# A change to a kernel

A Trainium2 kernel in raw Bass. Each change is traced through the code before it is run; then its result is given, and at the end why.

## The inputs

From the reference program:

~~~python
D_MODEL = 1024
BATCH = 1
SEQ = 256
DEPTH = 2
N_META = 16
N_A_LAYERS = DEPTH // 2
N_B_LAYERS = DEPTH - N_A_LAYERS
POOL_WINDOWS = (2, 4, 8, 16)
POOL_GROUP = D_MODEL // len(POOL_WINDOWS)
SB_HEADS = 16
SB_HEAD_DIM = D_MODEL // SB_HEADS
Q_BLOCK = 128
PEER_HEADS = 8
PEER_N_KEYS = 128
PEER_N_EXPERTS = PEER_N_KEYS * PEER_N_KEYS
PEER_TOPK = 16
PEER_QUERY_DIM = 256
PEER_HALF = PEER_QUERY_DIM // 2
PEER_CHUNK = 16
EPS = 1e-6
DEPTH_2 = 1
MEM_LEN = 256
MOBA_HEADS = 8
MOBA_HEAD_DIM = 64
MOBA_BLOCK = 256
MOBA_TOPK = 3
MOBA_Q_CHUNK = 32
RET_HEADS = 4
RET_QK_DIM = 128
RET_V_DIM = 128
RET_CHUNK = 128
ROPE_BASE = 10000.0
MEM_HEADS = 4
MEM_HEAD_DIM = 128
REL_BUCKETS = 32
REL_MAX_DIST = 2048
D_FF = 2816
CONV_WIDTH = 3
NEG_INF = -1e30
MOBA_W = MOBA_HEADS * MOBA_HEAD_DIM
RET_QK_W = RET_HEADS * RET_QK_DIM
RET_V_W = RET_HEADS * RET_V_DIM
MEM_W = MEM_HEADS * MEM_HEAD_DIM
IN_SPLIT_AT = tuple(int(s) for s in np.cumsum(IN_SIZES)[:-1])
D_IN = int(sum(IN_SIZES))
def setup_inputs(seed=0):
    out = dict(first_inputs(seed))
    for name, value in second_inputs(seed + 1).items():
        if name != "x":
            out[name + "_2"] = value
    return out
def setup_inputs(seed=0):
    import zlib
    import numpy as np
    out = dict(_drawn_inputs(seed))
    spreads = {}
    factors = {'kv_norm': 2.816,
     'k_norm': 5.648,
     'q_norm': 5.212,
     'g_mix_2': 4.879,
     'ret_gn_gain_2': 8.0,
     'g_mem_2': 8.0,
     'g_ffn_2': 14.77,
     'conv_b_2': 15.024,
     'g_final_2': 8.096,
     'rel_bias_2': 3.389}
    for name, (base, spread) in spreads.items():
        noise = np.random.default_rng([zlib.crc32(name.encode()), seed]).standard_normal(out[name].shape)
        drawn = base * np.exp(spread * noise) if base else spread * noise
        out[name] = jnp.asarray(drawn.astype(out[name].dtype))
    for name, factor in factors.items():
        out[name] = (out[name] * factor).astype(out[name].dtype)
    return out
~~~

## The kernel

This version passes the check below. Parts that the changes do not touch are left out, as marked.

~~~python
from contextlib import ExitStack
import numpy as np
import concourse.bass as bass
from concourse import mybir
D = 1024
SEQ = 256
META = 16
LTOK = SEQ + META
DC = D // 128
EPS = 1e-6
NEG = -1e30
EXPERTS = 128 * 128
PEER_H = 8
# ... lines 14 to 16 left out
RET_DK = 128
R = 6
NU = 6
# ... lines 20 to 25 left out
TILES = [(0, 128), (128, 128), (256, META)]
# ... lines 27 to 36 left out
ORDER = ["pool", "wq"] + FRONT + ["mem_k", "mem_v", "vr", "gr", "va", "qr", "kr", "qa", "ka", "qm",
# ... lines 38 to 41 left out
PLAN_PE = [dict(kv=5, v=7, k=19, q=31, qe=36, kt=38, qt=41, stick=43, o=68, oe=72, f1=76, wq=77, wqe=82, qr=83, sc=85,
                wq2=85, wqe2=90, qr2=91, sc2=93),
           dict(kv=5, v=7, k=12, q=17, qe=22, kt=24, qt=27, stick=29, o=67, oe=71, f1=75, wq=76, wqe=81, qr=82, sc=84,
                wq2=84, wqe2=89, qr2=90, sc2=92)]
PLAN_DVE = [dict(kv=4, xT=6, kd=33, kn=35, qd=38, qn=40, stick=44, o=69, f1=74, topk=87, topk2=107, end=126),
            dict(kv=4, xT=6, kd=18, kn=20, qd=24, qn=26, stick=30, o=68, f1=73, topk=86, topk2=106, end=126)]
PLAN_ACT = [dict(kv=4, v=20, k=32, ks=34, kt=40, q=38, qs=39, qt=42, stick=44, o=69, f1=74, wq=80, wqe=83, sc=86, wq2=88,
                 wqe2=91, sc2=94, topk=87, topk2=107, end=126),
            dict(kv=4, v=13, k=18, ks=19, kt=26, q=24, qs=25, qt=28, stick=30, o=68, f1=73, wq=79, wqe=82, sc=85, wq2=87,
                 wqe2=90, sc2=93, topk=86, topk2=106, end=126)]
# ... lines 52 to 61 stand in the diff
    return (5 * 2 * H * 4 + 6 + 5 * H * 3) / pick_steps(H)
LAG = 2
Y_AT = 3
META_ROWS_AT = 56
YR_AT = 4
V_BEHIND = 2
PAIRS = [(0, 1, 16, 0), (1, 3, 8, 16), (4, 4, 4, 40), (8, 8, 1, 56)]
COL = {}
_at = 0
for _name, _n in [("mix0", 8), ("mix1", 8), ("kvn", 8), ("gmix", 8), ("gmem", 8), ("gffn", 8),
# ... lines 72 to 74 left out
NCOL = _at
# ... lines 76 to 80 left out
NCST = _at
# ... lines 82 to 88 left out
def program(nc, xin, metain, units, cols, cst, cs2, poolm, bc_rows, peer_u, peer_v, mem, rel, out):
# ... lines 90 to 98 left out
    with ctx:
# ... lines 100 to 102 left out
        def S(name):
            if name not in sems:
                sems[name] = ctx.enter_context(nc.semaphore(name))
            return sems[name]
        h = sb("h", [128, 3, D])
        hn = sb("hn", [128, 3, D])
        xT = sb("xT", [128, DC, LTOK])
        colc = sb("colc", [128, NCOL])
        cstc = sb("cstc", [128, NCST])
# ... lines 112 to 114 left out
        bcF = sb("bcF", [128, D])
        hsum = sb("hsum", [128, 48])
        nmx = sb("nmx", [128, 16])
        def cc(name, n, p=128):
            return cstc[0:p, CST[name]:CST[name] + n]
        ident = cc("ident", 128)
        def gcol(name, i=0):
            return colc[:, COL[name] + i:COL[name] + i + 1]
# ... lines 123 to 132 left out
        a1 = sb("a1", [128, A1W])
        ug = a1[:, 0:NU * 1024].rearrange("p (n d) -> p n d", d=1024)
        vg = a1[:, NU * 1024:A1W].rearrange("p (n d) -> p n d", d=1024)
# ... lines 136 to 138 left out
        def take2(n, at=None):
# ... lines 140 to 170 left out
        firsts = sb("firsts", [128, 16])
# ... lines 172 to 174 left out
        poolP = a1[:, 0:4 * 3 * LTOK].rearrange("p (g s t) -> p g s t", g=4, s=3)
        bcP = a1[:, 4096:5120]
# ... lines 177 to 238 left out
        ps = ctx.enter_context(nc.psum_tensor("ps", [128, 8, 512], fp32))
        trev_d = nc.dram_tensor("trev_scratch", [8, 384], fp32, kind="Internal").ap()
        def ps2(b, p=128):
            return ps[0:p, b:b + 2, :].rearrange("p a n -> p (a n)")
# ... lines 243 to 246 left out
        U0, in_dram = {}, []
# ... lines 248 to 250 left out
            in_dram += range(start_of[whole][0] + off, start_of[whole][0] + off + n)
        KEYS0, KEYS1 = start_of["keys"][0], start_of["keysA"][0]
        apart = [k + m for k in (KEYS0, KEYS1, start_of["keysB"][0]) for m in range(2)]
        assert sorted(in_dram + apart) == list(range(N_UNITS))
# ... lines 255 to 261 stand in the diff
        ring_no = {n: i for i, n in enumerate(ring_units)}
        assert ring_no[U0["wqA"]] % 2 == ring_no[U0["wqB"]] % 2 == R % 2 == 0
        def weights(n, m=1):
            if n in KEPT:
                return kept[:, KEPT[n]:KEPT[n] + m, :]
            if n in early_at:
                return early_at[n].unsqueeze(1)
            return wring[:, ring_no[n] % R:ring_no[n] % R + m, :]
        def loaded(n):
            if n in KEPT:
                return S("kept"), 16 * len(set(KEPT.values()))
            if n in early_at:
                return (S("ahead0"), 32) if n < U0["wq"] else (S("ahead1"), 64) if n < U0["wq"] + 4 else (S("ahead2"), 64)
# ... lines 275 to 277 left out
        AT, n_ = {}, [0, 0, 0, 0]
# ... lines 279 to 302 left out
            return 16 + SLOTS <= n < 16 + 3 * SLOTS and (n - 16) % SLOTS < ACT_FROM and (n - 16) % SLOTS % 3 == 0
        pe_slots, dve_slots, act_slots = [0], [0], [0]
        for n in range(16 + 4 * SLOTS):
            pe_slots.append(pe_slots[-1] + (not on_dve(n)))
# ... lines 307 to 312 stand in the diff
        COL2 = {14: 21, 17: 22, 18: 23, 19: 24, 20: 25}
        def half(a):
            return slice(a * 512, (a + 1) * 512)
        block = ctx.enter_context(nc.Block())
        @block.sync
        def _(sp):
            poolD = poolm.rearrange("p (g s t) -> p g s t", g=4, s=3)
            sp.dma_start(h[:, 0, :], xin[0:128, :]).then_inc(S("ld_h"), 16)
# ... lines 321 to 334 stand in the diff
                    sp.dma_start(early[:, 0:128], cs2[:, CS2["flip"]:CS2["flip"] + 128]).then_inc(S("ld_e"), 16)
                    sp.dma_start(early[:, 128:896], cs2[:, CS2["bucket"]:NCS2]).then_inc(S("ld_e"), 16)
                    sp.dma_start(tsb[0:32, 0:8], rel).then_inc(S("ld_e"), 16)
                if n == SPLIT0 + R + AHEAD:
                    sp.wait_ge(S("w_used"), SPLIT0 + AHEAD)
                    sp.dma_start(late[:, 128:2688], cs2[:, CS2["cosq"]:CS2["bucket"]]).then_inc(S("ld_m"), 16)
                    sp.dma_start(bcG, bc_rows[3:4, 0:512].to_broadcast([128, 512])).then_inc(S("ld_m"), 16)
                if n == U0["in_z"]:
                    sp.dma_start(bcL, bc_rows[4:5, :].to_broadcast([128, D])).then_inc(S("ld_s"), 16)
                if n == U0["oA"]:
                    sp.wait_ge(S("turned"), AT["kvA"][3] + 2)
                    for m in range(2):
                        sp.dma_start(keys1[m], units[KEYS1 + m, :, :]).then_inc(S("ld_k"), 16)
                if n == U0["mem_k"]:
                    sp.wait_ge(S("eidx"), tk_number(1, 1, 4))
                    sp.dma_start(memx[:, :, :], mem.rearrange("(t p) d -> p t d", p=128)).then_inc(S("ld_mem"), 16)
                if n in early_at:
                    sp.dma_start(early_at[n], units[in_dram[n], :, :]).then_inc(loaded(n)[0], 16)
# ... lines 353 to 359 stand in the diff
                if i >= R:
                    sp.wait_ge(S("w_used"), ring_units[i - R] + 1)
                sp.dma_start(wring[:, i % R, :], units[in_dram[n], :, :]).then_inc(S(f"w{i % R}"), 16)
            for t in range(2):
                for a in range(2):
                    sp.wait_ge(S("fin"), 5 if t else a + 1)
                    sp.dma_start(out[t * 128:(t + 1) * 128, half(a)], hn[:, t, half(a)]).then_inc(S("stored"), 16)
            sp.wait_ge(S("stored"), 64)
# ... lines 368 to 370 left out
            def to(self, n):
                for k in range(self.n, min(int(n) - self.lag, SLOTS)):
                    self.slot(k)
                    self.n = k + 1
# ... lines 375 to 380 left out
        def _(g):
# ... lines 382 to 389 left out
                                     bass.IndirectOffsetOnAxis(ap=eidx[:, t, k:k + 1], axis=0))\
                    .then_inc(S(f"u{n % NU}"), 16)
            def row_v(t, k, n):
                if n >= NV and on_dve(n - NV):
# ... lines 394 to 401 stand in the diff
            for l in range(2):
                for t, base in gathers(l):
                    count = 16 if t == 2 else SLOTS
                    for k in range(count + V_BEHIND):
# ... lines 406 to 412 left out
        def _(pe):
            owed = {}
            def claim(*banks):
                for b in banks:
                    if b in owed:
                        pe.wait_ge(*owed.pop(b))
            def owe(sem, val, *banks):
                for b in banks:
                    owed[b] = (S(sem), val)
            unit_n = [0]
            def unit():
                n = unit_n[0]
                unit_n[0] += 1
                pe.wait_ge(*loaded(n))
                return weights(n)[:, 0, :]
            def used(ins):
                ins.then_inc(S("w_used"), 1)
            def transposes(tag, src, tiles, chunks=DC, tb=6):
                for n, t in enumerate(tiles):
                    P = TILES[t][1]
                    pe.wait_ge(S("x_ready"), AT[tag][2] + n + 1)
# ... lines 434 to 437 left out
                    last.then_inc(S("turned"), 1)
# ... lines 439 to 454 left out
            def cols_out(J, N, reader, banks, first=0, between=None, c0=0, x=xT):
                for j in range(J):
                    w = unit()
                    b = banks[j % len(banks)]
                    claim(b)
                    for c in range(DC):
                        last = nc.tensor.matmul(ps[:, b, 0:N], w[:, c * 128:(c + 1) * 128], x[:, c, c0:c0 + N],
                                                start=c == 0, stop=c == DC - 1)
                    used(last)
                    owe(reader, first + j + 1, b)
                    if between:
                        between(j + 1)
            def x_at(c, c0, P):
                return xT[:, c, c0:c0 + P]
            pe.wait_ge(S("zeroed"), 1)
# ... lines 470 to 506 stand in the diff
                    if t == 2:
                        used(last)
# ... lines 509 to 515 stand in the diff
                    nc.tensor.matmul(ps[0:P, b + j, :], zb[:, 0:P], zb[:, :], start=True, stop=False)
            def keep_warm(n, b):
                claim(b)
                for _ in range(n):
                    nc.tensor.matmul(ps[:, b, :], zb[:, 0:128], zb[:, :], start=True, stop=True)
            def turn_half(tag, t, tb, a, ready, done):
                claim(tb + a)
                pe.wait_ge(S("x_ready"), ready)
                for c in range(4):
                    last = nc.tensor.transpose(ps[:, tb + a, c * 128:(c + 1) * 128],
                                               hn[:, t, (4 * a + c) * 128:(4 * a + c + 1) * 128], ident)
                last.then_inc(S("turned"), 1)
                owe("turned_out", AT[tag][3] + done, tb + a)
# ... lines 529 to 541 left out
            def sums_end(t, m, b=6):
# ... lines 543 to 545 left out
                for j in range(2):
                    e = slice(j * 512, (j + 1) * 512)
# ... lines 548 to 553 left out
            def q_unit(w, j, a, b):
                for c in range(DC):
                    last = nc.tensor.matmul(ps[:, j % 2, a:b], w[:, c * 128:(c + 1) * 128], xT[:, c, a:b],
                                            start=c == 0, stop=c == DC - 1)
                return last
            def head_scores(hd, tiles):
# ... lines 560 to 572 stand in the diff
            def head_unit(j):
# ... lines 574 to 620 stand in the diff
            pe.wait_ge(S("x_row"), 2)
            for j in range(2):
                last = nc.tensor.matmul(ps[:, j, :], m_rep, hn[0:META, 2, half(j)], start=True, stop=True)
            last.then_inc(S("m_row"), 1)
            owe("dot", 16 + SLOTS, 0, 1)
            first.to(SLOTS + LAG)
            sums_end(0, 1)
            sums_begin(META, META_BANK)
            for k in range(16):
                sums_slot(META, k, m_base + k, 16 * ((m_base + k) // NV + 1), META_BANK)
            sums_end(2, 2, META_BANK)
            def front(i, bg):
# ... lines 633 to 644 left out
                def tok_turned(src, P, sem, val, done, reader, first, b=2):
# ... lines 646 to 659 left out
                def query_half(hf, stage, end, turn_at, score_at):
                    for m in range(4):
# ... lines 662 to 668 left out
                        last.then_inc(S("w_used"), 2)
# ... lines 670 to 678 left out
                    pe.wait_ge(S("ld_k"), 64)
# ... lines 680 to 689 left out
                pe.wait_ge(S("turned_out"), AT["kv" + X][3] + len(kvt))
# ... lines 691 to 713 left out
                pe.wait_ge(S("turned_out"), AT["f1" + X][3] + 1)
# ... lines 715 to 718 left out
            def stick(i, tick):
# ... lines 720 to 732 left out
                def after(p):
                    n = 8 * i + p
                    sp_ = t_of(p, nk * 256).rearrange("p (r k n) -> p r k n", r=2, k=nk)
                    pe.wait_ge(S("sp"), n + 1)
# ... lines 737 to 899 left out
            def ahead(i, t):
                n, u, b0 = SPLIT0 + i, i % 4, (0, 4)[i // 4]
# ... lines 902 to 931 left out
            def ret_scores(hd):
                b = 4 + hd % 2
                pe.wait_ge(S("rot"), 4 + hd + 1)
# ... lines 935 to 1008 left out
            for n in range(12):
# ... lines 1010 to 1019 left out
                if n == YR_AT:
                    for t, b in enumerate(YR_BANKS):
                        pe.wait_ge(S("x_ready"), AT["yr"][2] + t + 1)
# ... lines 1023 to 1027 left out
            def turn_merged(t):
                pe.wait_ge(S("x_ready"), AT["mg"][2] + t + 1)
# ... lines 1030 to 1077 left out
        def _(act):
# ... lines 1079 to 1083 left out
            def root(tag, ap):
                act.wait_ge(S("var_ready"), AT[tag][1] + 1)
# ... lines 1086 to 1088 left out
            def hh(t):
                return h[0:TILES[t][1], t, :]
            def t_out(tag, tiles, dst, scale=1.0, tb=6):
                for n, t in enumerate(tiles):
                    c0, P = TILES[t]
                    act.wait_ge(S("turned"), AT[tag][3] + n + 1)
                    nc.scalar.activation(dst(c0, P), ps2(tb).rearrange("p (c n) -> p c n", n=128)[:, :, 0:P],
                                         ACT.Copy, scale=scale).then_inc(S("turned_out"), 1)
            def tokens_ev(units_done, tiles, dst, sem, func=ACT.Copy, b0=0):
                act.wait_ge(S("w_used"), units_done)
                for n, t in enumerate(tiles):
                    nc.scalar.activation(dst(t), ps2(b0 + 2 * n, TILES[t][1]), func).then_inc(S(sem), 1)
            act.preload_act_table_set("sqrt_and_others")
            act.wait_ge(S("ld_h"), 32)
            act.wait_ge(S("zeroed"), 4)
            squares("n0", hh, hT, [0], 0)
            root("n0", rs[:, 0:2])
# ... lines 1106 to 1116 stand in the diff
                    .then_inc(S("gelu"), 1)
            def coef(t, k, n):
                c, p = slice(k % 8, k % 8 + 1), pe_slots[n]
                act.wait_ge(S("gelu"), n + 1)
                nc.scalar.activation(cga[:, c], gel[:, c], ACT.Copy, scale=gates[t][:, k:k + 1]).then_inc(S("cga"), 1)
                act.wait_ge(S("cga"), act_slots[n + 1])
                unit_mat, W = (cc("sel", 16), 16) if t == 2 else (ident, 128)
                if p >= ND:
                    act.wait_ge(S("vsum"), p + 1 - ND)
                nc.scalar.activation(diag[:, p % ND, 0:W], unit_mat, ACT.Copy, scale=cga[:, c]).then_inc(S("diag_a"), 1)
# ... lines 1127 to 1135 left out
            def x_row(t):
                nc.scalar.activation(ps2(4), hT(t), ACT.Copy).then_inc(S("x_row"), 1)
            def y_out(t, m):
                act.wait_ge(S("y_pe"), m)
                nc.scalar.activation(hh(t), ps2(META_BANK if t == 2 else 6, TILES[t][1]), ACT.Copy).then_inc(S("y"), 1)
            def gate_exps(l, t, h0=0):
                q = tk_number(l, t, h0)
                act.wait_ge(S("gx"), q)
                G = gates[t][:, 16 * h0:16 * (h0 + PICKS[q - 1][3])]
                nc.scalar.activation(G, G, ACT.Exp).then_inc(S("ge"), 1)
            def f0_root(tag, t):
                act.wait_ge(S("mix0_h"), t + 1)
                squares(tag, hh, hT, [t], 3 + t)
                root(tag, rs[:, 3 + t:4 + t])
            def f0_out(tag, t):
                t_out(tag, [t], lambda c0, P: xT[:, :, c0:c0 + P])
            def q_out(a, b, hd):
                nc.scalar.activation(qT0[:, 2 * hd % 4:2 * hd % 4 + 2, a:b], ps[:, 0:2, a:b], ACT.Copy)\
                    .then_inc(S("q0_ev"), 1)
            def scores_out(hd, tiles):
                e = slice(256 * hd, 256 * hd + 256)
                for t in tiles:
                    if t == 2:
                        nc.scalar.activation(s_meta[0:META, e], ps[0:META, 3, 0:256], ACT.Copy).then_inc(S("scM"), 1)
                        act.wait_ge(S("scM"), hd + 1)
                        act.dma_start(s_m[hd * META:(hd + 1) * META, :], s_meta[0:META, e]).then_inc(S("md"), 16)
# ... lines 1162 to 1201 stand in the diff
                todo.append((int(a + (b - a) * gate_share(H)), gate_exps, (0, t, h0)))
            for k, what, of in sorted(todo, key=lambda x: x[0]):
                first.to(k)
                what(*of)
            first.to(SLOTS)
            x_row(1)
# ... lines 1208 to 1211 left out
            def front(i, bg):
# ... lines 1213 to 1218 left out
                def rstd_64(sums, ln, n, done):
                    act.preload_act_table_set("natural_log_exp_and_others")
                    nc.scalar.activation(sums, sums, ACT.Ln, bias=eps[:, :], scale=1.0 / 64).then_inc(S(ln), 1)
                    act.wait_ge(S(ln), n)
                    nc.scalar.activation(sums, sums, ACT.Exp, scale=-0.5).then_inc(S(done), 1)
# ... lines 1224 to 1233 left out
                act.wait_ge(S("w_used"), U0["k" + X] + 8)
# ... lines 1235 to 1242 left out
                act.wait_ge(S("w_used"), U0["q" + X] + 8)
                nc.scalar.activation(kq_tok[2], ps2(0), ACT.Copy)
                nc.scalar.activation(kq_sq[2], ps2(0), ACT.Square).then_inc(S("q_raw"), 1)
# ... lines 1246 to 1249 left out
                for n, t in enumerate(kvt):
                    P, k0 = TILES[t][1], (256 if t == 2 else 128 * t)
                    act.wait_ge(S("kt_pe"), 2 * i + n + 1)
                    nc.scalar.activation(kT[:, :, k0:k0 + P], ps2((2, 0)[n]).rearrange("p (c n) -> p c n", n=128)[:, :, 0:P],
                                         ACT.Copy, scale=gcol("knorm")).then_inc(S("k_norm"), 1)
# ... lines 1255 to 1265 left out
                def query_raw(b):
                    act.wait_ge(S("w_used"), U0["wq" + X] + 4 * b + 4)
                    nc.scalar.activation(s_sb1[:, 512 * b:512 * b + 512], ps[:, b, :], ACT.Copy).then_inc(S("q1_raw"), 1)
# ... lines 1269 to 1290 left out
            def stick(i, tick):
# ... lines 1292 to 1304 left out
                def out_(p):
                    n = 8 * i + p
                    act.wait_ge(S("o_pe"), n + 1)
                    nc.scalar.activation(oT[:, p, :], ps[:, 3, 384:512], ACT.Copy).then_inc(S("o_ev"), 1)
# ... lines 1309 to 1330 left out
            def w_high(n):
                if SPLIT0 <= n < N_RING:
                    act.wait_ge(*loaded(n))
                    if n >= SPLIT0 + AHEAD:
                        act.wait_ge(S("w_used"), n + 1 - high_places(n))
                    nc.scalar.activation(high(n), weights(n)[:, 0, :], ACT.Copy).then_inc(S("w_high"), 1)
            def x_high(tag, t, c0=0, c1=DC, done=1):
                act.wait_ge(S("turned_out"), AT[tag][3] + done)
                nc.scalar.activation(xH[:, c0:c1, t * 128:(t + 1) * 128],
                                     xT[:, c0:c1, t * 128:(t + 1) * 128], ACT.Copy).then_inc(S("x_high"), 1)
# ... lines 1341 to 1344 left out
            def root_sum(tag, col):
                act.wait_ge(S("var_ready"), AT[tag][1] + 1)
# ... lines 1347 to 1354 left out
            for j in range(4):
                bg.to(SIDE["mem_k"] + 3 * (j + 1))
                act.wait_ge(S("w_used"), U0["mem_k"] + j + 1)
                nc.scalar.activation(kmT[:, j, :], ps[:, j % 2, 0:256], ACT.Copy).then_inc(S("km_ev"), 1)
            bg.to(SIDE["trev"])
            act.wait_ge(S("w_used"), U0["mem_v"] + 4)
            for t in range(2):
                nc.scalar.activation(vmem[:, t, :], ps[:, 2 + t, :], ACT.Copy).then_inc(S("vm_ev"), 1)
# ... lines 1363 to 1401 left out
            n0 = U0["qr"]
# ... lines 1403 to 1413 left out
            def soft_e(n):
# ... lines 1415 to 1418 left out
                if n < 8:
                    spans, src, scale = [(0, 128), (128, 384)], p_, 1.0
                else:
                    spans, src, scale = [(0, 256), (256, 512)], ps[:, n % 2, :], RET_DK ** -0.5
# ... lines 1423 to 1426 left out
            def soft_tev(n):
# ... lines 1428 to 1431 left out
                nc.scalar.activation(pw[:, n % 2, 512:512 + w_], ps[:, 2, 0:w_], ACT.Copy).then_inc(S("pt_ev"), 1)
            def soft_oev(n):
# ... lines 1434 to 1440 left out
                nc.scalar.activation(dst, ps[r, 4, 0:256], ACT.Copy).then_inc(S("y_high"), 1)
            n0 = U0["in_z"]
            soft_e(0)
            for n in range(12):
                w_high(n0 + 2 * n + 2)
                if n == 0:
                    act.wait_ge(S("var_ready"), AT["ry"][1] + 1)
                    nc.scalar.activation(tsb[:, 16:24], tsb[:, 16:24], ACT.Ln).then_inc(S("k_ln"), 1)
                    act.wait_ge(S("k_ln"), 3)
                    nc.scalar.activation(tsb[:, 16:24], tsb[:, 16:24], ACT.Exp, scale=-0.5).then_inc(S("std_ready"), 1)
# ... lines 1451 to 1462 left out
                if n % 2:
                    m = n // 2
                    act.wait_ge(S("w_used"), n0 + 4 * m + 4)
# ... lines 1466 to 1470 left out
            n0 = U0["br"]
# ... lines 1472 to 1477 left out
            def merged_high(t, a=None):
# ... lines 1479 to 1481 left out
                nc.scalar.activation(xH[:, cs, e], P2[:, cs, :], ACT.Copy).then_inc(S("x_high"), 1)
# ... lines 1483 to 1503 left out
            def a_high(j):
                act.wait_ge(S("a_T"), j + 1)
                nc.scalar.activation(aH[:, j, :], aT[:, j % 2, :], ACT.Copy).then_inc(S("a_high"), 1)
            n0 = U0["up"]
            for j in range(FFC):
                for k in range(2):
                    m = k * FFC + j
                    w_high(n0 + 2 * j + k + 2)
                    act.wait_ge(S("w_used"), n0 + 2 * j + k + 1)
                    if j >= 2:
                        act.wait_ge(S("a_T"), j - 1)
                    nc.scalar.activation(up_cv[:, j % 2, k, :], ps[:, (2 * j + k) % 6, 0:256], ACT.Identity,
                                         scale=gcol("convw", 88 + m), bias=gcol("convb", m)).then_inc(S("cv0"), 1)
# ... lines 1517 to 1532 left out
            nc.scalar.activation(hn[:, 1, half(0)], hn[:, 1, half(0)], ACT.Copy, scale=rs[:, 20:21]).then_inc(S("fin"), 1)
        @block.vector
        def _(dve):
# ... lines 1536 to 1543 left out
            def hh(t):
                return h[0:TILES[t][1], t, :]
            def rstd(tag, src, dst, n_wait, width):
                if n_wait:
                    dve.wait_ge(S("squared"), AT[tag][0] + n_wait)
                v.tensor_scalar(dst, src, 1.0 / width, EPS, ALU.mult, ALU.add).then_inc(S("var_ready"), 1)
                dve.wait_ge(S("std_ready"), AT[tag][1] + 1)
                link(v.reciprocal(dst, dst))
            def norm(tag, tiles, col, src=hh, gain=None, dst=hT):
                rstd(tag, ss[:, col:col + len(tiles)], rs[:, col:col + len(tiles)], len(tiles), D)
                for n, t in enumerate(tiles):
                    P = TILES[t][1]
                    r = rs[0:P, col + n:col + n + 1]
                    if gain is None:
                        i = v.tensor_scalar(dst(t), src(t), r, None, ALU.mult)
                    else:
                        i = v.scalar_tensor_tensor(hT(t), src(t), r, gain[0:P, :], ALU.mult, ALU.mult)
                    i.then_inc(S("x_ready"), 1)
            def t_out(tag, tiles, gain, free=None, tb=6, dst=xT):
                if free is not None:
                    dve.wait_ge(S("w_used"), free)
                for n, t in enumerate(tiles):
                    c0, P = TILES[t]
                    dve.wait_ge(S("turned"), AT[tag][3] + n + 1)
                    v.tensor_tensor(dst[:, :, c0:c0 + P], ps2(tb).rearrange("p (c n) -> p c n", n=128)[:, :, 0:P],
                                    gains(gain, P), ALU.mult).then_inc(S("turned_out"), 1)
            def add_h(units_done, sem, tiles):
                dve.wait_ge(S("w_used"), units_done)
                for n, t in enumerate(tiles):
                    v.tensor_tensor(hh(t), hh(t), ps2(2 * n, TILES[t][1]), ALU.add).then_inc(S(sem), 1)
            dve.wait_ge(S("zeroed"), 4)
            dve.wait_ge(S("ld_h"), 32)
            v.scalar_tensor_tensor(hT(2), hh(2), 1.0, hh(2), ALU.mult, ALU.mult, accum_out=ss[0:META, 1:2])\
# ... lines 1577 to 1586 stand in the diff
                w4 = weights(u)[:, 0, :].rearrange("p (g c d) -> p g c d", g=2, c=2)
# ... lines 1588 to 1604 stand in the diff
                e = slice(16 * h0, 16 * (h0 + H))
                e2 = slice(32 * h0, 32 * (h0 + H))
                scores_ = s_m if t == 2 else s_sb0[t] if l == 0 else s_sb1
                scores_ = scores_[:, 256 * h0:256 * (h0 + H)]
# ... lines 1609 to 1692 left out
                v.tensor_tensor(eidx[:, t, e], ia[:, e], ib[:, e], ALU.add).then_inc(S("eidx"), 1)
# ... lines 1694 to 1699 left out
            def dot(t, k, n):
                dve.wait_ge(S(f"u{n % NU}"), 16 * (n // NU + 1))
                if t < 2 and k == 0:
                    dve.wait_ge(S("x_row"), n // SLOTS + (2 if n >= SLOTS else 1))
# ... lines 1704 to 1738 left out
                return slot
            def flush(t, base, n):
                for k in (n - 2, n - 1):
                    coef(t, k, base + k, gates[t][:, k:k + 1])
# ... lines 1743 to 1748 stand in the diff
                if t == 2:
                    dve.wait_ge(S("md"), 16 * PEER_H)
                else:
                    dve.wait_ge(S("sc" + "AB"[t]), h0 + PICKS[tk_number(0, t, h0) - 1][3])
# ... lines 1753 to 1757 left out
            def front(i, bg):
# ... lines 1759 to 1764 left out
                def head_sums(sq, sem, val, cols):
                    dve.wait_ge(S(sem), val)
                    return v.tensor_reduce(hsum[0:sq.shape[0], cols], sq.rearrange("p (g e) -> p g e", e=64), AX, ALU.add)
                def heads_scaled(tok, cols, sem):
# ... lines 1769 to 1779 left out
                dve.wait_ge(S("w_used"), U0["wq"] + 16 if i == 0 else U0["wqA"] + 16)
                for n, t in enumerate(kvt):
                    P = TILES[t][1]
                    c0 = 128 if t == 2 else TILES[t][0]
                    dve.wait_ge(S("turned"), AT["kv" + X][3] + n + 1)
# ... lines 1785 to 1788 left out
                    last.then_inc(S("turned_out"), 1)
# ... lines 1790 to 1799 left out
                head_sums(kq_sq[2], "q_raw", i + 1, slice(32, 48)).then_inc(S("q_sum"), 1)
# ... lines 1801 to 1806 left out
                dve.wait_ge(S("w_used"), U0["o" + X] + 8)
                v.tensor_tensor(hh(i), hh(i), ps2(0), ALU.add).then_inc(S("wo_h"), 1)
# ... lines 1809 to 1815 left out
            def stick(i, tick):
# ... lines 1817 to 1819 left out
                def logits(p):
# ... lines 1821 to 1825 left out
                    v.scalar_tensor_tensor(z_.rearrange("p (r w) -> p r w", r=2), ps[:, 0:2, 0:W], 0.125, valid,
                                           ALU.mult, ALU.add).then_inc(S("z_sb"), 1)
                    dve.wait_ge(S("z_sb"), n + 1)
                    v.scalar_tensor_tensor(t_, z_, -1.0, z_, ALU.mult, ALU.min).then_inc(S("tmin"), 1)
                def softplus(p):
# ... lines 1831 to 1833 left out
                    v.scalar_tensor_tensor(t_, z_, 0.0, t_, ALU.max, ALU.add).then_inc(S("sp"), 1)
# ... lines 1835 to 1862 left out
            def x_low(t):
                e = slice(t * 128, (t + 1) * 128)
                dve.wait_ge(S("x_high"), 1)
                v.tensor_tensor(xL[:, :, e], xT[:, :, e], xH[:, :, e], ALU.subtract).then_inc(S("x_low"), 1)
# ... lines 1867 to 1873 left out
            dve.wait_ge(S("turned"), AT["nm"][3] + 2)
            v.tensor_tensor(pw[0:8, 0, 0:384], ps[0:8, 0, 0:384], cs2_("future", 0, 384)[0:8, :],
                            ALU.add).then_inc(S("trev_sb"), 1)
# ... lines 1877 to 1887 left out
            def mean_square(tag, col):
                dve.wait_ge(S("squared"), AT[tag][0] + 2)
                v.tensor_tensor(rs[:, col:col + 1], ss[:, col:col + 1], ss[:, COL2[col]:COL2[col] + 1], ALU.add)\
                    .then_inc(S("var_ready"), 1)
            def inverse(tag, col):
                dve.wait_ge(S("std_ready"), AT[tag][1] + 1)
                link(v.reciprocal(rs[:, col:col + 1], rs[:, col:col + 1]))
            def scaled_halves(t, col):
                for a in range(2):
                    v.tensor_scalar(hn[:, t, half(a)], h[:, t, half(a)], rs[:, col:col + 1], None, ALU.mult)\
                        .then_inc(S("x_ready"), 1)
            def t_out_half(tag, t, gain, tb, a, done):
                dve.wait_ge(S("turned"), AT[tag][3] + done)
                v.tensor_tensor(xT[:, 4 * a:4 * a + 4, t * 128:(t + 1) * 128],
                                ps[:, tb + a, :].rearrange("p (c n) -> p c n", n=128),
                                gains(gain, 128)[:, 4 * a:4 * a + 4, :], ALU.mult).then_inc(S("turned_out"), 1)
# ... lines 1904 to 1910 left out
            dve.wait_ge(S("squared"), AT["n2B"][0] + 1)
# ... lines 1912 to 1946 left out
            n0 = U0["qr"]
# ... lines 1948 to 2004 left out
            n0 = U0["in_z"]
# ... lines 2006 to 2031 left out
                        v.tensor_tensor(y4[:, t, :], y4[:, t, :], vtok[:, 2, t, :], ALU.mult).then_inc(S("x_ready"), 1)
            soft_y(11)
            n0 = U0["br"]
# ... lines 2035 to 2116 left out
            n0 = U0["up"]
# ... lines 2118 to 2166 left out
def _pack_units(a):
# ... lines 2168 to 2172 left out
    kv, wq = a["w_kv"], a["peer_wq"]
# ... lines 2174 to 2192 left out
def _constants():
# ... lines 2194 to 2201 left out
    cst = np.concatenate([np.asarray(x, f) for x in c1], axis=1)
# ... lines 2203 to 2208 left out
    scale = f(RET_DK ** -0.5)
    decay = np.zeros((128, 4, 384))
    for hd in range(4):
# ... lines 2212 to 2234 left out
    for s, (c0, P) in enumerate(TILES):
        poolm[0:P, :, s, :] = pool[:, c0:c0 + P, :].transpose(1, 0, 2)
    return cst, cs2, poolm.reshape(128, -1)
def kernel(**inputs):
# ... lines 2239 to 2241 left out
    cst, cs2, poolm = _constants()
# ... lines 2243 to 2258 left out
~~~

## The check

Each version is built for the chip and then run in the instruction-level simulator with its race detector on. The run must end, and the outputs must be finite and agree with the reference within bounds. A version can fail by a data race, a semaphore race, a deadlock, NaN or inf, wrong values, a read of memory that it has not written, or a refusal by the build. The simulator fills memory that was never written with NaN and refuses most reads of bytes that still belong to an earlier tile. The race detector takes semaphore waits and drains, with what follows from them, as order. Queue order serves between TensorE's matmuls and transposes, except in the row-tile case below; on another engine it does not order a compute instruction's write after an earlier compute instruction's read, whatever the distance. It also counts as data races, when nothing orders them, two engines on one PSUM bank and 32-partition quadrant, reads included; two matmuls from different row tiles of one tiling mode into one bank and quadrant; and two Pool instructions in which different Q7 cores both read or both write the same 16 partitions, the cores being counted from each operand's start partition. A wait on an engine's compute instruction covers its earlier compute instructions. Most reads of SBUF or PSUM bytes last written under another tensor's name are refused, padding included.

## Change 1, to the kernel above

~~~diff
--- before.py
+++ after.py
@@ -52,10 +52,9 @@
 ACT_FROM = 86
 PICKS = [(0, 0, 0, 1), (0, 0, 1, 1), (0, 0, 2, 2), (0, 0, 4, 2), (0, 0, 6, 2), (0, 2, 0, 1), (0, 1, 0, 4), (0, 1, 4, 4),
          (1, 0, 0, 4), (1, 0, 4, 4), (1, 1, 0, 4), (1, 1, 4, 4)]
-PICK_AT = {(0, 1): (4, 12), (0, 2): (17, 27), (0, 4): (33, 45), (0, 6): (49, 59), (2, 0): (58, 66), (1, 0): (66, 92), (1, 4): (92, 118)}
-HEAD_AT = {2: 0, 3: 7, 4: 15, 5: 23, 6: 31, 7: 39}
-WARM = 18
-POOL_LEAD = 3
+PICK_AT = {(0, 1): (4, 12), (0, 2): (18, 28), (0, 4): (33, 45), (0, 6): (49, 59), (2, 0): (58, 66), (1, 0): (66, 92), (1, 4): (92, 118)}
+HEAD_AT = {2: 4, 3: 9, 4: 16, 5: 23, 6: 31, 7: 39}
+WARM = 22
 def pick_steps(H):
     return 5 * 2 * H * 4 + 6 + 5 * H * 3 + 8 + 6 * 4 * H
 def gate_share(H):
@@ -255,7 +254,7 @@
         assert len(in_dram) == N_RING
         KEPT = {U0["wq" + x] + 12 + m: m for x in "AB" for m in range(4)}
         early_at = {U0["pool"] + m: vg[:, m, :] for m in range(2)}
-        early_at.update({U0["wq"] + m: vg[:, 2 + m, :] for m in range(4)})
+        early_at.update({U0["wq"] + m: vg[:, 4 + m, :] for m in range(4)})
         for m, place in enumerate([late[:, 2048:3072], late[:, 3072:4096], acc[:, :], a2[:, A2W - 1024:A2W]]):
             early_at[U0["wq"] + 10 + m] = place
         ring_units = [n for n in range(N_RING) if n not in KEPT and n not in early_at]
@@ -307,6 +306,8 @@
             dve_slots.append(dve_slots[-1] + on_dve(n))
             act_slots.append(act_slots[-1] + on_act(n))
         META_BANK = 2
+        POOL_BM = (2, 3, 4, 5, 6, 7, 2, 3)
+        MIX_BANKS = (0, 2, 0)
         Z_BANKS = [(3, 5), (6, 7)]
         YR_BANKS = (6, 7)
         X_PARTS = {"n2A": 0, "n2B": 1, "mg": 3, "n3": 6}
@@ -321,14 +322,15 @@
             sp.dma_start(h[0:META, 2, :], metain).then_inc(S("ld_h"), 16)
             sp.dma_start(poolP[:, :, 0, :], poolD[:, :, 0, :]).then_inc(S("ld_p"), 16)
             sp.dma_start(poolP[0:META, :, 2, :], poolD[0:META, :, 2, :]).then_inc(S("ld_p"), 16)
+            sp.dma_start(colc[:, :], cols).then_inc(S("ld_p"), 16)
             sp.dma_start(h[:, 1, :], xin[128:256, :]).then_inc(S("ld_xB"), 16)
             sp.dma_start(poolP[:, :, 1, 128:256], poolD[:, :, 1, 128:256]).then_inc(S("ld_xB"), 16)
-            sp.dma_start(cstc[:, :], cst).then_inc(S("ld_c"), 16)
-            sp.dma_start(colc[:, :], cols).then_inc(S("ld_c"), 16)
+            sp.dma_start(bcP, bc_rows[2:3, :].to_broadcast([128, D])).then_inc(S("ld_s"), 16)
             for n in range(N_RING):
-                if n == 2:
-                    sp.dma_start(bcP, bc_rows[2:3, :].to_broadcast([128, D])).then_inc(S("ld_s"), 16)
+                if n == U0["wq"]:
+                    sp.dma_start(cstc[:, :], cst).then_inc(S("ld_c"), 16)
                     sp.dma_start(bcF[:, :], bc_rows[0:1, :].to_broadcast([128, D])).then_inc(S("ld_f"), 16)
+                if n == U0["wq"] + 2:
                     for m in range(2):
                         sp.dma_start(keys0[:, m * 1024:(m + 1) * 1024], units[KEYS0 + m, :, :]).then_inc(S("ld_k"), 16)
                 if n == U0["wqA"]:
@@ -353,7 +355,7 @@
                     continue
                 if n in KEPT:
                     if n < U0["wqB"]:
-                        sp.wait_ge(S("sc0_pe"), PEER_H + 1)
+                        sp.wait_ge(S("sc0_pe"), PEER_H + 2)
                         sp.dma_start(weights(n)[:, 0, :], units[in_dram[n], :, :]).then_inc(S("kept"), 16)
                     continue
                 i = ring_no[n]
@@ -394,8 +396,8 @@
                     g.wait_ge(S("vdve"), dve_slots[n + 1 - NV])
                 elif n >= NV:
                     g.wait_ge(S("vsum"), pe_slots[n + 1 - NV])
-                elif n < 6:
-                    g.wait_ge(S("w_used"), U0["wq"] + max(0, n - 1))
+                else:
+                    g.wait_ge(S("w_used"), U0["wq"] + max(0, n - 3))
                 g.indirect_dma_start(vg[:, n % NV, :], None, peer_v,
                                      bass.IndirectOffsetOnAxis(ap=eidx[:, t, k:k + 1], axis=0))\
                     .then_inc(S(f"v{n % NV}"), 16)
@@ -470,37 +472,41 @@
             for _ in range(WARM):
                 nc.tensor.matmul(ps[:, 7, :], zb[:, 0:128], zb[:, :], start=True, stop=True)
             pe.wait_ge(S("zeroed"), 4)
-            pe.wait_ge(S("ld_p"), 32)
+            pe.wait_ge(S("ld_p"), 48)
             def pool_first(c):
+                P_ = poolP[:, c // 2, :, :]
                 e = slice(c * 128, (c + 1) * 128)
-                nc.tensor.matmul(ps[:, c, 0:LTOK], hn[:, 0, e], poolP[:, c // 2, 0, :], start=True, stop=False)
-                if c == 0:
-                    pe.wait_ge(S("x_ready"), AT["n0"][2] + 2)
-                meta_at = ((c // 2) * 3 + 2) * LTOK
-                meta_cols = a1[0:META, meta_at:meta_at + 512].rearrange("p (a b) -> p a b", b=256)[:, :, 0:META]
-                nc.tensor.matmul(ps[:, c, :].rearrange("p (a b) -> p a b", b=256)[:, :, 0:META], hn[0:META, 2, e],
-                                 meta_cols, start=False, stop=False)
-            pe.wait_ge(S("x_ready"), AT["n0"][2] + 1)
-            for c in range(POOL_LEAD):
+                nc.tensor.matmul(ps[:, c, 0:128], hn[:, 0, e], P_[:, 0, 0:128], start=True, stop=False)
+                nc.tensor.matmul(ps[:, c, 0:META], hn[0:META, 2, e], P_[0:META, 2, 0:META], start=False, stop=True)\
+                    .then_inc(S("pool_pe"), 1)
+                owe("pool_ev", c + 1, c)
+            def pool_rest(c):
+                P_, b = poolP[:, c // 2, :, :], POOL_BM[c]
+                e = slice(c * 128, (c + 1) * 128)
+                claim(b)
+                nc.tensor.matmul(ps[:, b, 0:128], hn[:, 1, e], P_[:, 1, 128:256], start=True, stop=False)
+                nc.tensor.matmul(ps[:, b, 0:16], hn[:, 0, e], P_[:, 0, 128:144], start=False, stop=True)
+                nc.tensor.matmul(ps[:, b, 128:LTOK - 128], hn[0:META, 2, e], P_[0:META, 2, 256:LTOK], start=True, stop=True)\
+                    .then_inc(S("pool_pe"), 1)
+                owe("pool_ev", DC + c + 1, b)
+            pe.wait_ge(S("x_ready"), AT["n0"][2] + 2)
+            for c in range(DC):
                 pool_first(c)
             pe.wait_ge(S("ld_xB"), 32)
             pe.wait_ge(S("x_ready"), AT["n0B"][2] + 1)
-            for c in range(DC):
-                nc.tensor.matmul(ps[:, c, 128:256], hn[:, 1, c * 128:(c + 1) * 128], poolP[:, c // 2, 1, 128:256],
-                                 start=False, stop=True).then_inc(S("pool_pe"), 1)
-                owe("pool_ev", c + 1, c)
-                if c + POOL_LEAD < DC:
-                    pool_first(c + POOL_LEAD)
+            for c in range(4):
+                pool_rest(c)
             pe.wait_ge(S("pool_ev"), DC)
             pe.wait_ge(S("pw"), 2)
             mix_w = [unit(), unit()]
             def mix(t, halves=(0, 1)):
                 c0, P = TILES[t]
+                b0 = MIX_BANKS[t]
                 for u in halves:
-                    claim(2 * t + u)
+                    claim(b0 + u)
                     for g in range(2):
                         for c in range(2):
-                            last = nc.tensor.matmul(ps[0:P, 2 * t + u, g * 256:(g + 1) * 256],
+                            last = nc.tensor.matmul(ps[0:P, b0 + u, g * 256:(g + 1) * 256],
                                                     xT[:, 4 * u + 2 * g + c, c0:c0 + P],
                                                     mix_w[u][:, (2 * g + c) * 256:(2 * g + c + 1) * 256],
                                                     start=c == 0, stop=c == 1)
@@ -509,7 +515,7 @@
                 if t < 2:
                     last.then_inc(S("mix_pe"), 1)
                 if halves[-1] == 1:
-                    owe("mix0_h", t + 1, 2 * t, 2 * t + 1)
+                    owe("mix0_h", t + 1, b0, b0 + 1)
             def sums_begin(P, b=6):
                 claim(b, b + 1)
                 for j in range(2):
@@ -560,13 +566,15 @@
                 for t in tiles:
                     c0, P = TILES[t]
                     b, o = ((2, 0), (2, 256), (3, 0))[t]
-                    if t != 1:
+                    if t != 1 or tiles[0] == 1:
                         claim(b)
                     for j in (2 * hd, 2 * hd + 1):
                         last = nc.tensor.matmul(ps[0:P, b, o:o + 128], qT0[:, j % 4, c0:c0 + P],
                                                 keys0[:, j * 128:(j + 1) * 128], start=True, stop=True)
                         o += 128
                 last.then_inc(S("sc0_pe"), 1)
+                if tiles == [0]:
+                    owe("scA", hd + 1, 2)
                 if 1 in tiles:
                     owe("scB", hd + 1, 2)
                     owe("scM", hd + 1, 3)
@@ -574,47 +582,54 @@
                 w = unit()
                 claim(j % 2)
                 used(q_unit(w, j, 0, LTOK))
-                owe("q0_ev", j // 2 + 2, j % 2)
+                owe("q0_ev", j // 2 + 3, j % 2)
             def f0_turned(tag, t):
                 transposes(tag, lambda t: hn[0:TILES[t][1], t, :], [t])
             mix(0)
-            mix(1)
-            mix(2, (0,))
+            for c in range(4, DC):
+                pool_rest(c)
             for a in range(2):
                 turn_half("f0A", 0, 6, a, AT["f0A"][2] + 1, 2)
-            mix(2, (1,))
             pe.wait_ge(S("turned_out"), AT["f0A"][3] + 2)
-            w2 = [unit(), unit()]
-            claim(0, 1)
-            for j in range(2):
-                last = q_unit(w2[j], j, 0, 128)
-            last.then_inc(S("q00_pe"), 1)
-            pe.wait_ge(S("q0_ev"), 1)
-            pe.wait_ge(S("ld_k"), 32)
-            head_scores(0, [0])
+            w4 = [unit() for _ in range(4)]
+            for hd in range(2):
+                claim(0, 1)
+                for j in range(2):
+                    last = q_unit(w4[2 * hd + j], j, 0, 128)
+                last.then_inc(S("q00_pe"), 1)
+                owe("q0_ev", hd + 1, 0, 1)
+                pe.wait_ge(S("q0_ev"), hd + 1)
+                pe.wait_ge(S("ld_k"), 32)
+                head_scores(hd, [0])
+            pe.wait_ge(S("pool_ev"), 2 * DC)
+            mix(1)
+            mix(2)
             f0_turned("f0B", 1)
             f0_turned("f0M", 2)
             pe.wait_ge(S("turned_out"), AT["f0M"][3] + 1)
-            for j in range(2):
-                used(q_unit(w2[j], j, 128, LTOK))
-                owe("q0_ev", 2, j)
-            pe.wait_ge(S("q0_ev"), 2)
-            pe.wait_ge(S("scA"), 1)
+            def head_rest(hd):
+                claim(0, 1)
+                for j in range(2):
+                    used(q_unit(w4[2 * hd + j], j, 128, LTOK))
+                owe("q0_ev", hd + 3, 0, 1)
+            head_rest(0)
+            pe.wait_ge(S("q0_ev"), 3)
             head_scores(0, [1, 2])
-            head_unit(2)
-            head_unit(3)
-            pe.wait_ge(S("q0_ev"), 3)
-            head_scores(1, [0, 1, 2])
             (_, a_base), (_, m_base), (_, b_base) = gathers(0)
             sums_begin(128)
             first = beside(a_base)
+            first.to(3)
+            head_rest(1)
+            first.to(5)
+            pe.wait_ge(S("q0_ev"), 4)
+            head_scores(1, [1, 2])
             for hd, a in HEAD_AT.items():
                 first.to(a)
                 head_unit(2 * hd)
                 first.to(a + 4)
                 head_unit(2 * hd + 1)
                 first.to(a + 7)
-                pe.wait_ge(S("q0_ev"), hd + 2)
+                pe.wait_ge(S("q0_ev"), hd + 3)
                 head_scores(hd, [0, 1, 2])
             first.to(META_ROWS_AT)
             claim(0, 1)
@@ -1106,11 +1121,17 @@
             act.wait_ge(S("ld_xB"), 32)
             squares("n0B", hh, hT, [1], 2)
             root("n0B", rs[:, 2:3])
-            act.wait_ge(S("ld_c"), 32)
+            act.wait_ge(S("ld_p"), 48)
             for c in range(DC):
                 act.wait_ge(S("pool_pe"), c + 1)
-                nc.scalar.activation(xT[:, c, :], ps[:, c, 0:LTOK], ACT.Copy, scale=gcol("mix0", c))\
+                nc.scalar.activation(xT[:, c, 0:128], ps[:, c, 0:128], ACT.Copy, scale=gcol("mix0", c))\
                     .then_inc(S("pool_ev"), 1)
+            def pool_out(c):
+                act.wait_ge(S("pool_pe"), DC + c + 1)
+                nc.scalar.activation(xT[:, c, 128:LTOK], ps[:, POOL_BM[c], 0:LTOK - 128], ACT.Copy, scale=gcol("mix0", c))\
+                    .then_inc(S("pool_ev"), 1)
+            for c in range(6):
+                pool_out(c)
             def gelu(k, n):
                 act.wait_ge(S("dot"), n + 1)
                 nc.scalar.activation(gel[:, k % 8:k % 8 + 1], dots[:, k % 8:k % 8 + 1], ACT.Gelu)\
@@ -1162,40 +1183,47 @@
                     else:
                         nc.scalar.activation(s_sb0[t][:, e], ps[:, 2, 256 * t:256 * t + 256], ACT.Copy)\
                             .then_inc(S("sc" + "AB"[t]), 1)
+            act.wait_ge(S("pool_pe"), 2 * DC)
             f0_root("f0A", 0)
+            for c in (6, 7):
+                pool_out(c)
             act.wait_ge(S("turned"), AT["f0A"][3] + 1)
             nc.scalar.activation(xT[:, 0:4, 0:128], ps[:, 6, :].rearrange("p (c n) -> p c n", n=128), ACT.Copy)\
                 .then_inc(S("turned_out"), 1)
+            for hd in range(2):
+                act.wait_ge(S("q00_pe"), hd + 1)
+                q_out(0, 128, hd)
+                act.wait_ge(S("sc0_pe"), hd + 1)
+                scores_out(hd, [0])
+            x_row(0)
+            gate_exps(0, 0, 0)
             f0_root("f0B", 1)
             f0_root("f0M", 2)
-            act.wait_ge(S("q00_pe"), 1)
-            q_out(0, 128, 0)
-            act.wait_ge(S("sc0_pe"), 1)
-            scores_out(0, [0])
             f0_out("f0B", 1)
             f0_out("f0M", 2)
             act.wait_ge(S("x_ready"), AT["f0M"][2] + 1)
             act.dma_start(bcF[:, :], bc_rows[1:2, :].to_broadcast([128, D])).then_inc(S("ld_f"), 16)
-            x_row(0)
-            act.wait_ge(S("w_used"), U0["wq"] + 2)
-            q_out(128, LTOK, 0)
-            act.wait_ge(S("sc0_pe"), 2)
-            scores_out(0, [1, 2])
+            def rest_q(hd):
+                act.wait_ge(S("w_used"), U0["wq"] + 2 * hd + 2)
+                q_out(128, LTOK, hd)
+            def rest_s(hd):
+                act.wait_ge(S("sc0_pe"), hd + 3)
+                scores_out(hd, [1, 2])
             def head_q(hd):
                 act.wait_ge(S("w_used"), U0["wq"] + 2 * hd + 2)
                 q_out(0, LTOK, hd)
             def head_s(hd):
-                act.wait_ge(S("sc0_pe"), hd + 2)
+                act.wait_ge(S("sc0_pe"), hd + 3)
                 scores_out(hd, [0, 1, 2])
-            gate_exps(0, 0, 0)
-            head_q(1)
-            head_s(1)
+            rest_q(0)
+            rest_s(0)
             nc.scalar.activation(m_rep.rearrange("p (a b) -> p a b", b=META),
                                  ident[0:META, 0:META].unsqueeze(1).to_broadcast([META, PEER_H, META]), ACT.Copy)\
                 .then_inc(S("x_row"), 1)
             (_, a_base), (_, m_base), (_, b_base) = gathers(0)
             first = beside(a_base, 0, 0)
-            todo = [(a + 6, head_q, (hd,)) for hd, a in HEAD_AT.items()]
+            todo = [(2, rest_q, (1,)), (4, rest_s, (1,))]
+            todo += [(a + 6, head_q, (hd,)) for hd, a in HEAD_AT.items()]
             todo += [(a + 8, head_s, (hd,)) for hd, a in HEAD_AT.items()]
             for (t, h0), (a, b) in PICK_AT.items():
                 H = PICKS[tk_number(0, t, h0) - 1][3]
@@ -1577,10 +1605,7 @@
                 .then_inc(S("squared"), 1)
             norm("n0", [0, 2], 0)
             norm("n0B", [1], 2)
-            dve.wait_ge(S("ld_c"), 32)
-            for a0, A, B, at in PAIRS:
-                v.tensor_scalar(firsts[:, a0:a0 + A], cc("iota", 16)[:, a0:a0 + A], float(B), float(at - a0 * B),
-                                ALU.mult, ALU.add)
+            dve.wait_ge(S("ld_p"), 48)
             dve.wait_ge(S("ld_s"), 16)
             for u in range(2):
                 dve.wait_ge(*loaded(u))
@@ -1588,17 +1613,20 @@
                 v.tensor_tensor(w4, w4, bcP[:, 512 * u:512 * u + 512].rearrange("p (g d) -> p g d", g=2)
                                 .unsqueeze(2).to_broadcast([128, 2, 2, 256]), ALU.mult).then_inc(S("pw"), 1)
             dve.wait_ge(S("ld_f"), 16)
-            for t in range(3):
+            dve.wait_ge(S("ld_c"), 16)
+            for a0, A, B, at in PAIRS:
+                v.tensor_scalar(firsts[:, a0:a0 + A], cc("iota", 16)[:, a0:a0 + A], float(B), float(at - a0 * B),
+                                ALU.mult, ALU.add)
+            def mixed(t):
                 if t < 2:
                     dve.wait_ge(S("mix_pe"), t + 1)
                 else:
                     dve.wait_ge(S("w_used"), U0["pool"] + 2)
-                v.tensor_tensor(hh(t), hh(t), ps2(2 * t, TILES[t][1]), ALU.add).then_inc(S("mix0_h"), 1)
-                if t == 1:
-                    dve.wait_ge(S("turned"), AT["f0A"][3] + 2)
-                    v.tensor_copy(xT[:, 4:8, 0:128], ps[:, 7, :].rearrange("p (c n) -> p c n", n=128))\
-                        .then_inc(S("turned_out"), 1)
-                norm("f0" + "ABM"[t], [t], 3 + t, gain=bcF[:, :])
+                v.tensor_tensor(hh(t), hh(t), ps2(MIX_BANKS[t], TILES[t][1]), ALU.add).then_inc(S("mix0_h"), 1)
+            mixed(0)
+            norm("f0A", [0], 3, gain=bcF[:, :])
+            dve.wait_ge(S("turned"), AT["f0A"][3] + 2)
+            v.tensor_copy(xT[:, 4:8, 0:128], ps[:, 7, :].rearrange("p (c n) -> p c n", n=128)).then_inc(S("turned_out"), 1)
             def topk(l, t, h0=0, tick=lambda share: None):
                 q = tk_number(l, t, h0)
                 H = PICKS[q - 1][3]
@@ -1743,6 +1771,10 @@
             (_, a_base), (_, m_base), (_, b_base) = gathers(0)
             dve.wait_ge(S("scA"), 1)
             topk(0, 0, 0)
+            mixed(1)
+            mixed(2)
+            norm("f0B", [1], 4, gain=bcF[:, :])
+            norm("f0M", [2], 5, gain=bcF[:, :])
             bg = Beside(straight(0, a_base))
             for (t, h0), (a, b) in PICK_AT.items():
                 bg.to(a)
~~~

### Trace

1. The diff in order.
- Constants: PICK_AT (0,2) becomes 18..28, HEAD_AT 2/3/4 become 4/9/16, WARM is 22, POOL_LEAD goes.
- Early wq units move to `vg[:, 4 + m, :]`. POOL_BM and MIX_BANKS are new.
- SP: colc joins ld_p, ld_c carries only cst, bcP/bcF/keys0 are reordered, and the KEPT wait is PEER_H + 2.
- Pool: the v gather wait becomes `max(0, n - 3)`.
- PE: pooling is split into pool_first/pool_rest, mix banks change, heads 0 and 1 score tile 0 early.
- ACT: pool_out, with x_row(0) and gate_exps moved up. DVE: mixed(1), mixed(2) and two norms follow topk(0,0,0).

2. Loads. PE, ACT and DVE wait `ld_p` 48, all three DMAs. `ld_c` 16 is the one cst DMA, and DVE waits for it before `firsts`. PE reads ident first in turn_half, after `x_ready` of f0A, which DVE raises after that wait. ACT reads gcol only after ld_p 48. ld_f and ld_k have no visible SP wait in front of them. Any other ld_c wait would be on an omitted line.

3. Pooling values. Does the narrower set drop a term? The largest window is 16, so columns 128..142 alone need tile 0, and `P_[:, 0, 128:144]` covers them. The old meta operand already touched only 0:16 and 256:272; tile 1 only 128:256. Meta goes to ps columns 128:144, and pool_out copies 0:144 to xT 128:272. Widths agree.

4. Written bits. In pool_rest, start=True on 0:128 clears bank b and writes; start=False on 0:16 adds, bits being set; start=True on 128:144 clears bits, not data, by the Trainium skill's PSUM page. No matmul accumulates there afterwards, so 0:128 survives.

5. Banks in pooling. pool_first owes bank c to pool_ev c+1. pool_rest(0..3) claims 2,3,4,5, waiting pool_ev 3,4,5,6. `pool_ev` 8 precedes mix(0), on banks 0,1. pool_rest(4..7) claims 6,7,2,3 at pool_ev 7,8,9,10. ACT runs pool_out(0..5) first (pool_ev 14), so turn_half's claims of 13 and 14 are met. ACT's pool_out(6,7) then needs f0_root, which needs DVE's mixed(0) and PE's mix(0); no cycle.

6. squares f0A writes hT(0), which pool_rest reads as hn[:, 0]. `act.wait_ge(S("pool_pe"), 2 * DC)` covers every pool_rest first. DVE's later norm follows std_ready and so inherits this.

7. x_row(0) writes banks 4,5, which ACT itself read in pool_out(2,3). Queue order on ACT does not order that write. The chain: turn_half claims bank 6 at pool_ev 13, then raises turned, and ACT waits turned f0A+1 before x_row. Its hn[:, 0] read is ordered too, since turn_half waited x_ready. mix(2) no longer uses 4,5. That closes it.

8. Early heads. hd=0: claim(0,1) needs mix0_h 1; q00_pe 1; q0_ev 1; claim(2) needs pool_ev 15; sc0_pe 1; bank 2 owes scA 1. hd=1: claim(0,1) needs q0_ev 1, claim(2) scA 1; counts become 2. Then rest: q0_ev 3,4, sc0_pe 3,4; head 2 gives 5, which matches hd+3; head 7 gives sc0_pe 10 = PEER_H + 2. qT0 halves 0:2 and 2:4 are overwritten by heads 2 and 3 only after w_used from PE units that follow the older scores.

9. mix(1) waits pool_ev 16, claims bank 2 (scA 2) and 3 (pool_ev 16). mix(2) claims 0,1 (q0_ev 2). mixed(1) waits mix_pe 2, mixed(2) w_used 2. head_rest(0) claims mix0_h 3 on 0,1; head_scores(0,[1,2]) claims 2 because `tiles[0] == 1`, and 3, both mix0_h 2. f0B transposes use 6,7 after turned_out f0A+2.

10. Does DVE wait on ACT, and ACT on DVE, in a ring? DVE topk(0,0,0) needs scA 1. ACT gives scA 1 and 2, then x_row, then gate_exps waits gx 1 from that topk. Afterwards mixed(1), mixed(2) feed f0_root f0B and f0M; DVE's norm f0B waits std_ready after ACT's first root, then f0M likewise. No ring. Exchanges between DVE's mixed and its norms go through squared, so the same-engine reads are ordered; firsts is covered by mix0_h and the std_ready reply.

11. a1 reuse. poolP ends at 3264, bcP at 5120, both in ug. u gathers follow eidx, after topk, after scA, after PE's score, after all pool_rest; bcP was read earlier on DVE. vg slots 0,1 hold pool weights: n=0..3 wait w_used 2. Slot 4 waits 3, slot 7 waits 6: exactly units wq..wq+3, released in head_rest. Index 7 needs NV of at least 8; NV's line is omitted. The old `elif n < 6` after `n >= NV` only makes sense with NV above 6, so 8 fits.

12. Does that wait stall PE? first.to(3), with PE lag 2, runs slot 0, needing v0 only. head_rest(1) then raises w_used to 6, before slots 1 and 2. Gather 6 waits for 5, so it is free well before slot 6.

13. Interleave. ACT: rest_q(1) at 2, after slots 0,1; PE has issued head_rest(1) by then with only slot 0. rest_s(1) at 4, after slots 2,3; PE scores after slots 1,2. Head 2: PE units at 4 (no-op) and 8, so slots up to 5; ACT head_q at 10. An ND of at least 4 is enough for this, the same spacing a+4 against a+6 applied to every HEAD_AT entry.

14. topk(0,0,2) at 18 needs scA 4, from head_s(3) at 9+8=17. ACT then needs dots 0..16, and `bg.to(18)` issues 0..17 if DVE's lag is zero. PE's scores for head 3 come after slot 13. The margin is one slot. Last: head 7, at 47 before 49, margin two. topk(0,0,1) at 4 needs scA 2, present since step 8.

15. Weighing: every new bank, count and alias closes on a printed wait. The riskiest new access is x_row(0) into banks 4,5, closed by `act.wait_ge(S("turned"), AT["f0A"][3] + 1)` behind the bank-6 claim. What remains is omitted: NV, topk's scratch places, other ld_c waits. The forecast is a pass.

Verdict before the run: it passes the check (chance of passing: 75 in 100).

### Result

The version passed the check. It also gave the right result on a Trainium2 chip.

## Why change 1 passed

A near version failed with a data race:

~~~text
RaceCondition: Single-core race (core 0)
WRITE(hn) without proper synchronization with prior op READ(hn) which is PE instruction #65, but this WRITE is only synchronized with PE instructions through #64.
Prior Instruction I-4910 :  PE Matmult wait:S[pool_ev]>=9 out=[dt.float32@ps_set+1024:[[4096, 128], [1, 144]]] in=[dt.float32@a1_set+2576:[[14336, 128], [1, 144]], dt.float32@hn_set+768:[[3072, 128], [1, 128]]] start_tensor_calc=True stop_tensor_calc=False tile_size=(128, 128) tile_position=(0, 0) 
[cut]
~~~

From that version to this one:

~~~diff
--- before.py
+++ after.py
@@ -485,7 +485,7 @@
                 e = slice(c * 128, (c + 1) * 128)
                 claim(b)
-                nc.tensor.matmul(ps[:, b, 0:LTOK - 128], hn[:, 0, e], P_[:, 0, 128:LTOK], start=True, stop=False)
-                nc.tensor.matmul(ps[:, b, 0:128], hn[:, 1, e], P_[:, 1, 128:256], start=False, stop=False)
-                nc.tensor.matmul(ps[:, b, 128:LTOK - 128], hn[0:META, 2, e], P_[0:META, 2, 256:LTOK], start=False, stop=True)\
+                nc.tensor.matmul(ps[:, b, 0:128], hn[:, 1, e], P_[:, 1, 128:256], start=True, stop=False)
+                nc.tensor.matmul(ps[:, b, 0:16], hn[:, 0, e], P_[:, 0, 128:144], start=False, stop=True)
+                nc.tensor.matmul(ps[:, b, 128:LTOK - 128], hn[0:META, 2, e], P_[0:META, 2, 256:LTOK], start=True, stop=True)\
                     .then_inc(S("pool_pe"), 1)
                 owe("pool_ev", DC + c + 1, b)
@@ -1184,4 +1184,5 @@
                         nc.scalar.activation(s_sb0[t][:, e], ps[:, 2, 256 * t:256 * t + 256], ACT.Copy)\
                             .then_inc(S("sc" + "AB"[t]), 1)
+            act.wait_ge(S("pool_pe"), 2 * DC)
             f0_root("f0A", 0)
             for c in (6, 7):
~~~

The place most easily broken is the reuse of `hn[:, 0]`. `pool_rest` still reads it as an operand after `mix(0)`, while `f0_root("f0A", 0)` calls `squares(..., hT, [0], 3)`, which by its `hT` argument overwrites tile 0 (its body is not printed). Queue order on PE says nothing to ACT, so ACT needs a semaphore that covers the last reader.

Before `f0_root`, ACT has run `pool_out(0)` to `pool_out(5)`. The last of these waits `pool_pe` 14, which covers `pool_rest(5)`. `mix0_h` 1 covers PE only through `mix(0)`. `pool_rest(6)` and `pool_rest(7)` stay open until `act.wait_ge(S("pool_pe"), 2 * DC)`, value 16.

The near version lacked that line. Its message names the matmul with `wait:S[pool_ev]>=9`, output at ps+1024 (bank 2) and hn+768, which is `pool_rest(6)`. The printed PE matmuls before it are 22 warm, 16 `pool_first`, 12 `pool_rest`, 8 `mix(0)` and 6 `pool_rest`: 64, matching "through #64". The printed part of the message does not name the writing instruction; it is likely the ACT `squares` write, and the added wait comes before both that write and DVE's `norm` write. DVE's later `norm` write follows `std_ready` and inherits the order.

The other edit narrows the tile-0 matmul to 16 output columns and moves it to second place, with the start and stop flags changed to match. It still reads all of `hn[:, 0, e]`, so that by itself orders nothing against the write. The deciding rule, from the check and the message, is that a write must be ordered, by waits or drains and what follows from them, after every earlier read of the same bytes on another engine. The near version on a chip: not run.

The trace in hindsight. The forecast was right. Step 6 decided it: it names the `squares` write to `hT(0)`, the `pool_rest` reads of `hn[:, 0]`, and the `pool_pe` 16 wait that covers all of them. Step 15 ranks `x_row(0)` as riskier, although the near version broke at step 6's place.



Step 6 takes the body of `squares` from its call. Step 11 infers NV of at least 8, step 13 assumes ND of at least 4 and relies on an unprinted helper, and step 14 assumes a DVE lag of zero. The pass is consistent with all of these; it settles that the one-slot margin of step 14 does not deadlock and that no omitted `ld_c` wait blocks.

To carry over. When part of a matmul phase is moved later, find the last moved matmul that reads a buffer about to be overwritten, and check that the writer's semaphore value reaches that matmul and not just the evacuations already done.
